# A change to a kernel

A Trainium2 kernel in raw Bass. Each change is traced through the code before it is run; then its result is given, and at the end why.

## The inputs

From the reference program:

~~~python
D_MODEL = 1024
BATCH = 1
SEQ = 256
DEPTH = 2
EPS = 1e-6
NEG_INF = -1e30
HEAD_DIM = 64
ATT_HEADS = 8
ATT_WIDTH = ATT_HEADS * HEAD_DIM
MOBA_BLOCK = 256
MOBA_TOPK = 3
MOBA_Q_CHUNK = 32
ROPE_THETA = 10000.0
CONV_WIDTH = 256
CONV_GROUPS = 4
CONV_KERNEL = 31
GLA_HEADS = 4
GLA_DK = 64
GLA_DV = 64
GLA_KWIDTH = GLA_HEADS * GLA_DK
GLA_VWIDTH = GLA_HEADS * GLA_DV
GLA_GATE_RANK = 16
GLA_TAU = 16.0
GLA_CHUNK = 64
MIX_WIDTH = ATT_WIDTH + CONV_WIDTH + GLA_VWIDTH
IN_WIDTH = 3 * ATT_WIDTH + 2 * CONV_WIDTH + 2 * GLA_KWIDTH + 2 * GLA_VWIDTH + GLA_GATE_RANK
D_FF = 2816
FFN_RES = 0.5
N_MOD = 9
DEPTH_2 = 4
N_MIXERS = 3
MEM_LEN = 256
DA_HEADS = 8
DA_QK_DIM = 64
DA_V_DIM = 2 * DA_QK_DIM
Q_BLOCK = 128
REL_BUCKETS = 32
REL_MAX_DIST = 128
HG_EXPAND = 128
HG_HEADS = D_MODEL // HG_EXPAND
HG_V_DIM = D_MODEL // HG_HEADS
HG_CHUNK = 64
SG_CHUNK = 128
SG_GROUPS = 8
SG_WIDTH = D_MODEL
SG_GROUP_DIM = SG_WIDTH // SG_GROUPS
CA_HEADS = 4
CA_HEAD_DIM = D_MODEL // CA_HEADS
def setup_inputs(seed=0):
    out = dict(first_inputs(seed))
    for name, value in second_inputs(seed + 1).items():
        if name != "x":
            out[name + "_2"] = value
    return out
def setup_inputs(seed=0):
    import zlib
    import numpy as np
    out = dict(_drawn_inputs(seed))
    spreads = {}
    factors = {'ffn1_norm': 2.807,
     'q_norm': 8.0,
     'k_norm': 8.0,
     'conv_b': 2.83,
     'conv_norm_g': 2.887,
     'conv_norm_b': 5.801,
     'gla_gate_b': 5.476,
     'gla_out_norm': 5.093,
     'ffn2_norm': 3.195,
     'norm_cross_2': 8.0,
     'norm_mem_2': 8.0,
     'norm_final_2': 2.819,
     'da_lk1_2': 3.573,
     'da_lk2_2': 6.297,
     'da_subln_2': 3.188,
     'hg_lower_bounds_2': 5.121,
     'hg_onorm_2': 6.033,
     'sg_vnorm_2': 8.0}
    for name, (base, spread) in spreads.items():
        noise = np.random.default_rng([zlib.crc32(name.encode()), seed]).standard_normal(out[name].shape)
        drawn = base * np.exp(spread * noise) if base else spread * noise
        out[name] = __import__('jax').numpy.asarray(drawn.astype(out[name].dtype))
    for name, factor in factors.items():
        out[name] = (out[name] * factor).astype(out[name].dtype)
    return out
~~~

## The kernel

This version passes the check below. Parts that the changes do not touch are left out, as marked.

~~~python
from contextlib import ExitStack
from itertools import chain, cycle
import numpy as np
import concourse.bass as bass
from concourse import mybir
F32 = mybir.dt.float32
F32R = mybir.dt.float32r
I32 = mybir.dt.int32
ALU = mybir.AluOpType
ACT = mybir.ActivationFunctionType
AX = mybir.AxisListType
P = 128
D = 1024
KT = D // P
S = 256
# ... lines 16 to 18 left out
DFF = 2816
STEPS = DFF // 256
# ... lines 21 to 28 left out
ADA_BUFS = 4
# ... lines 30 to 96 left out
class Stage:
    def __init__(self, kind, i=None, gain=None, ready=None, bank=None, mod=None, source=None, free=None,
                 pos=None, reads=None, modnorm=None, units=None, src=None, name=None, l=None, mixer=None,
                 uses=None, ada=None, last=None, gn=None, heads=None, masked=None, pairs=None, tree=None,
# ... lines 101 to 103 left out
        self.i, self.gain, self.ready, self.bank = i, gain, ready, bank
        self.mod, self.source, self.free, self.pos = mod, source, free, pos
        self.reads, self.modnorm, self.units, self.src = reads, modnorm, units, src
        self.name, self.l, self.mixer, self.uses = name, l, mixer, uses
        self.ada, self.last, self.gn, self.heads = ada, last, gn, heads
        self.masked, self.pairs, self.tree, self.rope = masked, pairs, tree, rope
        self.j, self.layer, self.n, self.h, self.early, self.late = j, layer, n, h, early, late
        self.add, self.defer, self.turn, self.then, self.out = add, defer, turn, then, out
# ... lines 112 to 118 left out
class Unit:
    def __init__(self, pos, slot, use, read, what, cols=256, token_major=False, bank=True, b=None):
        self.pos, self.slot, self.use, self.read, self.bank = pos, slot, use, read, bank
        self.what, self.cols, self.token_major = what, cols, token_major
        self.b = slot if b is None else b
class Plan:
# ... lines 125 to 130 left out
    def unit(self, src, size, what, cols=256, token_major=False, bank=True, b=None):
        s = self.slot
        b = s if b is None else b
        u = Unit(len(self.stream), s, self.uses[s], self.reads[b], what, cols, token_major, bank, b)
        self.stream.append((s, self.uses[s], src, size))
        self.uses[s] += 1
        self.reads[b] += bank
        self.slot = (s + 1) % SLOTS
        return u
    def columns(self, w, c0, n, what, token_major=False, cols=256, bank=True):
        view = w.rearrange("(k p) m -> p k m", p=P)
        return [self.unit(view[:, :, c0 + 256 * i:c0 + 256 * i + cols], KT * cols, (what, i), cols, token_major, bank)
                for i in range(n)]
    def column(self, w, c0, what, i, b, token_major=False, cols=256, bank=True):
        view = w.rearrange("(k p) m -> p k m", p=P)
        return self.unit(view[:, :, c0 + 256 * i:c0 + 256 * i + cols], KT * cols, (what, i), cols, token_major, bank, b)
    def banks_beside(self, keys):
        beside = sorted({0, 1, 2, 3} - {u.b for u in keys}, reverse=True)
        first = 1 - beside[1] if beside[1] < 2 else 0
        return chain(beside, cycle((first, 1 - first)))
    def ffn(self, w_in, w_out):
        s = self.slot
        a_view = w_in.rearrange("(k p) m -> p k m", p=P)
        st = Stage(kind="ffn", uses=list(self.uses), reads=list(self.reads), pos=len(self.stream))
        st.slots = [(s + i) % SLOTS for i in range(SLOTS)]
        def ab(j):
            for half in (0, 1):
                c0 = half * DFF + 256 * j
                self.unit(a_view[:, :, c0:c0 + 256], UNIT, None)
        def out(j):
            for t in (2 * j, 2 * j + 1):
                self.unit(w_out[P * t:P * (t + 1), :], D, None, bank=False)
        ab(0)
        self.slot = s
        for j in range(1, STEPS):
            ab(j)
            out(j - 1)
        out(STEPS - 1)
        return st
def build(nc, a, out):
    ctx = ExitStack()
    with ctx:
# ... lines 173 to 206 left out
        ps = ctx.enter_context(nc.psum_tensor("ps", [P, 8, 512], F32))
# ... lines 208 to 230 left out
        ada_acc, ada_raw = work(3584, 4, 256), work(4608, ADA_BUFS, KT, 256)
# ... lines 232 to 274 left out
        q = {n: sem(n) for n in (
            "const_in const_rest mem_in token_in rows_first rows_in misc_in line_out bias_out aux_in "
            "rows_turned misc_turned bias_mm vec_copied tok_turned tok_copied pro_v pro_s c_ready "
            "ada_sum ada_red ada_col "
# ... lines 279 to 286 left out
        ada_landed = [sem(f"ada_landed{i}") for i in range(ADA_BUFS)]
# ... lines 288 to 314 left out
        H_DONE = [LEAD - 1 + sum(H_FILL[:g]) // 2 for g in range(len(H_FILL) + 1)]
        plan = Plan()
        stages = plan.stages
        tally = dict.fromkeys("add defer norm modnorm ffn gn heads masked pairs tree rope project out diff".split(), 0)
# ... lines 319 to 322 left out
        def norm(name, i, ready, bank, mod=None, source=None):
            st = Stage(kind="norm", i=take("norm"), gain=(name, KT * i), ready=ready, bank=bank, mod=mod,
                       source=source, free=last_use[0], pos=len(plan.stream), reads=list(plan.reads),
                       modnorm=take("modnorm", mod is not None))
# ... lines 327 to 331 left out
            stages.append(Stage(kind="project", units=units, src=src, name=name, l=l, free=()))
            return units
        def out_project(w, mod=None, banks=None):
            units = [plan.column(w, 0, "out", n, banks[n] if banks else plan.slot) for n in range(4)]
            last_use[0] = units[-1]
            stages.append(Stage(kind="out", mixer=stages[-1], units=units, mod=mod, i=take("out")))
            return [(read[u.b], u.read + 1) for u in units]
        def ffn(w_in, w_out, mod=None, ada=None):
            st = plan.ffn(w_in, w_out)
            st.i, st.mod, st.ada = take("ffn"), mod, ada
            b = st.slots[1]
            last_use[0] = Unit(0, b, st.uses[b] + STEPS - 1, 0, None)
            stages.append(st)
            return [(q["x_new"], 4 * st.i + p + 1) for p in range(4)]
        stages.append(Stage(kind="prologue"))
        norm("norm_mem_2", 0, [(q["tok_copied"], p + 1) for p in range(4)], 2, source="mem")
        stages.append(Stage(kind="start"))
# ... lines 349 to 355 stand in the diff
                     for n, (name, c0, i, cols) in enumerate(MIX_ORDER)]
            last_use[0] = units[-1]
            stages.append(Stage(kind="mix1", l=l, units=units, last=units[-1], gn=take("gn", 5), heads=take("heads", 8),
                                masked=take("masked", 8), pairs=take("pairs", 4), rope=take("rope", 4),
                                reads=list(plan.reads)))
            mixed = stages[-1]
            ready = out_project(a["mix_w_out"][l], mod=(l, 1), banks=(1, 2, 0, 3))
            mixed.out = stages[-1]
            norm("ffn2_norm", l, ready, 4, mod=(l, 2))
            ready = ffn(a["ffn2_w_in"][l], a["ffn2_w_out"][l], mod=(l, 2), ada=(32, 10 * (2,)) if l == 0 else None)
        for i in range(DEPTH2):
            wkv = a["ca_w_kv_2"][i]
            pos = len(plan.stream)
            keys = plan.columns(wkv, 0, 2, "xk")
            st = norm("norm_mix_2", i, ready, 4)
            st.early, st.add, st.pos = True, take("add"), pos
            keys = project("cross", keys, src="mem")
# ... lines 373 to 412 left out
            ready = out_project(w_out)
            pos = len(plan.stream)
            kunits = plan.columns(wkv, 512, 2, "xk2")
            st = norm("norm_cross_2", i, ready, 4)
# ... lines 417 to 423 left out
            ready = out_project(a["ca_w_o_2"][i])
            out_stage = stages[-1]
            out_stage.then = norm("norm_ffn_2", i, ready, 4)
            out_stage.then.defer, out_stage.then.add = take("defer"), take("add")
            ready = ffn(a["ffn_w_gu_2"][i], a["ffn_w_down_2"][i])
            stages[-1].defer, stages[-1].late = out_stage.then.defer, out_stage.then
        norm("norm_final_2", 0, ready, 2, source="final")
        stages.append(Stage(kind="final"))
        current = None
        for st in stages:
            if st.kind == "norm" and st.source is None:
                current = st.i
            st.h = current
        scaled_norms = [st for st in stages if st.kind == "norm" and st.defer is None]
        for turn, st in enumerate(scaled_norms):
# ... lines 439 to 455 left out
                while at[0] < n_stream and at[0] <= pos + far:
                    s, use, _, size = plan.stream[at[0]]
                    if last.get(s, -1) >= max(pos, 0):
                        return
                    split(s, use, size)
                    last[s] = at[0]
                    at[0] += 1
            return ahead
        def tiles4(v, cols, keep=slice(None)):
            return v.rearrange("p (c t) -> p c t", t=cols)[:, keep, :]
        def gate_parts(j):
            return (ghi[:, :, :], glo[:, :, :]) if j < STEPS - 1 else (fhi[:, 0:2, :], flo[:, 0:2, :])
        def ffn_pos(st, j):
            base = st.pos + 2 + 4 * (j - 1)
            return (st.pos, st.pos + 1, None, None) if j == 0 else (base, base + 1, base + 2, base + 3)
        def Lane_conv_s(l, k):
# ... lines 472 to 480 stand in the diff
            m = st.mixer
            if m.kind == "mix1":
                if k >= 6:
                    return q["gla_lo"], m.l + 1
                return (q["values_lo"], m.pairs + k + 1) if k < 4 else (q["conv_lo"], m.l + 1)
            if m.kind == "hgrn":
                return q["tree_lo"], tree_base(m.tree) + k // 2 + 1
            if m.kind == "sgu":
                return q["sgu_lo"], k // 2 + 1
            return q["values_lo"], m.pairs + k // 2 + 1
        def out_bank(st, n):
            b = st.units[n].b
            if st.mixer.kind == "mix1":
                return 6 if n == 3 else b
            taken = {"diff": (2, 3), "cross": (3,)}.get(st.mixer.kind, ())
            return 5 if n == 0 and b in taken else b
# ... lines 497 to 525 left out
        def _(sp):
            sent = [0]
            def load(semaphore, dst, src):
                sp.dma_start(dst, src).then_inc(semaphore, 16)
            def stream(upto):
                while sent[0] < min(upto, n_stream):
                    s, use, src, size = plan.stream[sent[0]]
                    if use == 0:
                        sp.wait_ge(*((q["tok_turned"], 4), (q["tok_turned"], 8), (q["norm_t"], 8),
                                     (q["line_out"], 16))[s])
                    if use > 0:
                        sp.wait_ge(hi_done[s], use)
                    if use > 0:
                        sp.wait_ge(lo_done[s], use)
                    dst = raw[:, s, 0:size]
                    if size == D:
                        load(landed[s], dst, src)
                    else:
                        load(landed[s], dst.rearrange("p (k m) -> p k m", k=KT), src)
# ... lines 545 to 551 stand in the diff
                view = a["ada_w"][l].rearrange("(k p) m -> p k m", p=P)
                load(ada_landed[u % ADA_BUFS], ada_raw[:, u % ADA_BUFS], view[:, :, 256 * w:256 * (w + 1)])
            for st in stages:
                if st.kind == "prologue":
                    c = a["constants"]
                    load(q["const_in"], con[:, 0:N_FIRST], c[:, 0:N_FIRST])
                    for name in FIRST_ROWS:
                        load_row(load, q["rows_first"], name)
                    load(q["mem_in"], tok_mem, a["mem_2"].rearrange("o (t p) d -> p (o t) d", p=P))
                    for u in range(2):
                        ada(u)
                    for u in range(2, ADA_BUFS):
                        ada(u)
                    load(q["token_in"], tok_x, a["x"].rearrange("o (t p) d -> p (o t) d", p=P))
                    for u in range(4, 6):
                        ada(u)
                    stream(1)
                    for u in range(6, 8):
                        ada(u)
                    stream(2)
                    sp.wait_ge(*PRO.at(0, "line"))
                    load(q["line_out"], line, bias_line[0:8, :])
                elif st.kind == "ffn":
                    stream(st.pos + 2)
                    if st.ada:
                        u, per = st.ada
# ... lines 578 to 584 stand in the diff
                            u += per[j]
                            if (st.i, j) == (0, 6):
                                c = a["constants"]
                                load(q["const_rest"], con[:, N_FIRST:], c[:, N_FIRST:N_RESIDENT])
# ... lines 589 to 594 stand in the diff
                        sp.wait_ge(q["bias_out"], 16)
                        src = bass.AP(tensor=scratch.tensor, offset=scratch.offset + P - 1,
                                      ap=[[8 * 384 - 1, P], [384, 8], [1, S]])
                        load(q["aux_in"], d_bias, src)
                    if st.kind == "sgu":
                        sp.wait_ge(q["ffn_lo"], STEPS * 5 + 1)
                        load(q["aux_in"], s_w, a["sg_w_s_2"][0].rearrange("g t s -> t g s"))
                        load(q["aux_in"], s_bias, a["sg_b_s_2"][0].partition_broadcast(P))
                    if st.kind == "out" and st.mixer.kind == "mix1" and st.mixer.l == 0:
                        sp.wait_ge(q["line_out"], 16)
                        load(q["bias_out"], scratch.rearrange("r h c -> r (h c)"),
                             line.rearrange("(o h) c -> o (h c)", o=1).broadcast_to([P, 8 * 384]))
                    stream(st.units[-1].pos + 1)
                elif st.kind == "final":
                    o = out.rearrange("o (t p) d -> p (o t) d", p=P)
                    for t in range(ST):
                        sp.wait_ge(q["final_c"], 4 * (t + 1))
# ... lines 612 to 628 left out
        def _(act):
# ... lines 630 to 667 left out
            def norm(st):
# ... lines 669 to 672 left out
                for p in range(4):
                    act.wait_ge(*st.ready[p])
                    if st.defer is not None:
# ... lines 676 to 680 left out
                if st.early or st.defer is not None:
# ... lines 682 to 688 left out
                if st.source == "final" or st.defer is not None:
                    return
                if st.free and st.source is None:
                    act.wait_ge(used[st.free.slot], st.free.use + 1)
                hi = mhi if st.source == "mem" else hhi
                for k in range(KT):
                    act.wait_ge(q["norm_t"], 8 * st.turn + k + 1)
                    if st.mod is None:
                        f(hi[:, k, :], norm_x[:, k, :], ACT.Copy).then_inc(q["norm_hi"], 1)
                    else:
                        l, n = st.mod
# ... lines 700 to 703 left out
            def ffn(st):
                A, B, _, O1 = st.slots
                lo0 = STEPS * st.i
                for j in range(STEPS):
                    pa, pb, o0, o1 = ffn_pos(st, j)
                    ahead(pa)
                    if st.defer is not None:
                        act.wait_ge(read[A], st.reads[A] + j + 1)
                        f(silu_a, silu_a, ACT.Silu).then_inc(q["ffn_silu"], 1)
                    else:
                        act.wait_ge(used[A], st.uses[A] + j + 1)
                        if st.reads[B] + j > 0:
                            act.wait_ge(read[B], st.reads[B] + j)
                        f(silu_a, ps[:, A, :], ACT.Silu).then_inc(read[A], 1)
                    ahead(pb)
                    if j:
                        ahead(o1, AHEAD if j < STEPS - 1 else 2)
                    act.wait_ge(read[B], st.reads[B] + j + 1)
                    if j < STEPS - 1 and st.uses[O1] + j > 0:
                        act.wait_ge(used[O1], st.uses[O1] + j)
                    f(gate_parts(j)[0], product, ACT.Copy).then_inc(q["ffn_hi"], 1)
                    if (st.i, j) == (0, 8):
                        rope_tables()
                    if (st.i, j) == (3, 1):
                        f(lam[:, 8:12], lam[:, 4:8], ACT.Exp).then_inc(q["c_ready"], 1)
                    if (st.i, j) == (3, 5):
                        act.wait_ge(*PRO.at(0, "mx_d"))
                        f(lb[:, 8:12, :], lb[:, 4:8, :], ACT.Exp).then_inc(q["c_ready"], 1)
                ahead(ffn_pos(st, STEPS)[3] - 2, 2)
# ... lines 733 to 1030 left out
            run = dict(prologue=prologue, start=start, norm=norm, ffn=ffn, project=project, mix1=mix1, diff=diff,
# ... lines 1032 to 1035 left out
        def _(dve):
# ... lines 1037 to 1050 left out
            def first_columns(st):
# ... lines 1052 to 1054 left out
                ada_pair(0, 0)
# ... lines 1056 to 1073 left out
            def prologue(st):
                first_columns(st)
                ada_pair(2, 1)
# ... lines 1077 to 1122 left out
            def ada_pair(u, s=0):
                for c in range(2):
                    dve.wait_ge(ada_landed[(u + c) % ADA_BUFS], 16 * ((u + c) // ADA_BUFS + 1))
                if reduced[s]:
                    dve.wait_ge(q["ada_red"], reduced[s])
                reduced[s] = u + 2
                for k in range(KT):
                    for c in range(2):
                        w, acc = ada_raw[:, (u + c) % ADA_BUFS, k, :], ada_acc[:, 2 * s + c, :]
                        if k == 0:
                            m = ts(acc, w, silu_c[:, 0:1], None, ALU.mult)
                        else:
                            dve.wait_ge(q["ada_sum"], summed(u) + 2 * k + c - 1)
                            m = stt(acc, w, silu_c[:, k:k + 1], acc, ALU.mult, ALU.add)
                        m.then_inc(q["ada_sum"], 1)
            def ada_columns(u0, u1, batch, bank):
                dve.wait_ge(q["ada_red"], u1)
                for l in range(DEPTH1):
                    a0, a1 = max(2 * u0, 72 * l), min(2 * u1, 72 * (l + 1))
                    if a0 < a1:
                        m = tt(mods[:, a0:a1], ps[:, bank, a0:a1], col(f"ada_b{l}", a0 - 72 * l, a1 - a0), ALU.add)
                m.then_inc(q["ada_col"], 1)
                dve.wait_ge(q["ada_col"], batch)
            def start(st):
                ada_pair(6, 0)
                ahead(-1, 1)
                ada_columns(0, 8, 1, 3)
            def add_up(st):
                for p in range(1, 4 if st.add is not None else 1):
# ... lines 1152 to 1162 left out
            def norm(st):
                i = st.i
                if st.defer is not None:
# ... lines 1166 to 1173 left out
                if st.mod is not None:
                    l, n = st.mod
# ... lines 1176 to 1180 left out
                dve.wait_ge(q["norm_rs"], i + 1)
                hi, lo = (mhi, mlo) if st.source == "mem" else (hhi, hlo)
                def low(k):
                    shift = 0.0
                    if st.mod is not None:
                        c = 72 * l + 24 * n + k
                        shift = mods[:, c:c + 1]
                    dve.wait_ge(q["norm_hi"], 8 * i + k + 1)
                    stt(lo[:, k, :], norm_x[:, k, :], shift, hi[:, k, :].bitcast(F32), ALU.add, ALU.subtract)\
                        .then_inc(q["norm_lo"], 1)
                src = mem if st.source == "mem" else x
                for k in range(KT):
                    g = gain[:, k:k + 1] if st.mod is not None else col(name, at + k)
                    stt(norm_x[:, k, :], src[:, k, :], g, rstd[:, 1, :], ALU.mult, ALU.mult).then_inc(q["norm_t"], 1)
                    if k and st.source != "final":
                        low(k - 1)
# ... lines 1197 to 1202 stand in the diff
                lo0 = STEPS * st.i
                A, B, _, O1 = st.slots
                for j in range(STEPS):
                    pa, pb, o0, o1 = ffn_pos(st, j)
                    ahead(pb if st.defer is None else pa)
                    if st.defer is not None:
                        n = STEPS * st.defer + j
                        dve.wait_ge(used[A], st.uses[A] + j + 1)
                        if j == 0:
                            dve.wait_ge(q["norm_rs"], st.late.i + 1)
                        if st.reads[B] + j > 0:
                            dve.wait_ge(read[B], st.reads[B] + j)
                        root = rstd[:, 1:2, :].broadcast_to([P, 2, S])
                        tt(silu_a, rows2(ps[:, A, :]), root, ALU.mult).then_inc(read[A], 1)
                        ahead(pb)
                        dve.wait_ge(q["ffn_silu"], n + 1)
                        tt(silu_a, silu_a, root, ALU.mult).then_inc(q["ffn_sr"], 1)
                        dve.wait_ge(used[B], st.uses[B] + j + 1)
                        if lo0 + j > 0:
                            dve.wait_ge(q["ffn_lo"], lo0 + j)
                        dve.wait_ge(q["ffn_sr"], n + 1)
                        tt(product, rows2(ps[:, B, :]), silu_a, ALU.mult).then_inc(read[B], 1)
                        ahead(o1 if j else pb + 1, AHEAD if j < STEPS - 1 else 2)
                        dve.wait_ge(q["ffn_hi"], lo0 + j + 1)
                        dve.wait_ge(read[B], st.reads[B] + j + 1)
                        hi, lo = gate_parts(j)
                        tt(lo, product, hi.bitcast(F32), ALU.subtract).then_inc(q["ffn_lo"], 1)
                        continue
                    dve.wait_ge(read[A], st.reads[A] + j + 1)
                    dve.wait_ge(used[B], st.uses[B] + j + 1)
                    if lo0 + j > 0:
                        dve.wait_ge(q["ffn_lo"], lo0 + j)
                    tt(product, silu_a, rows2(ps[:, B, :]), ALU.mult).then_inc(read[B], 1)
                    ahead(o1 if j else pb + 1, AHEAD if j < STEPS - 1 else 2)
# ... lines 1237 to 1243 stand in the diff
                    if (st.i, j) == (0, 4):
                        turned_angle("sin", turned_sin, 0.0)
                    if (st.i, j) == (0, 6):
                        turned_angle("cos", turned_cos, 0.25)
                    if (st.i, j) == (3, 2):
                        lambdas()
                    if (st.i, j) == (3, 4):
                        bounds_spread()
                    if (st.i, j) == (3, 6):
                        lower_bounds()
# ... lines 1254 to 1260 stand in the diff
                    if 4 * st.i > 0:
                        dve.wait_ge(q["x_new"], 4 * st.i)
                    ts(scale_out[:, :], mods[:, c:c + 8], 0.5, None, ALU.mult).then_inc(q["ffn_scale"], 1)
                    dve.wait_ge(q["ffn_scale"], st.i + 1)
                for p in range(4):
                    if p < 3:
                        dve.wait_ge(q["ffn_out"], 3 * st.i + p + 1)
                    else:
                        dve.wait_ge(used[B], st.uses[B] + STEPS + 1)
                    if st.mod:
                        for t in range(2):
                            k = 2 * p + t
                            m = stt(x[:, k, :], ps[:, 4 + p, 256 * t:256 * t + 256], scale_out[:, k:k + 1], x[:, k, :],
                                    ALU.mult, ALU.add)
                    else:
                        m = tt(x[:, 2 * p:2 * p + 2, :], x[:, 2 * p:2 * p + 2, :], rows2(ps[:, 4 + p, :]), ALU.add)
                    m.then_inc(q["x_new"], 1)
                ahead(ffn_pos(st, STEPS)[3] - 2, 2)
            def outp(st):
                for n, u in enumerate(st.units):
# ... lines 1281 to 1284 left out
                    if st.mod:
                        l, k3 = st.mod
# ... lines 1287 to 1326 left out
            def up(tree, L, Q, K, F):
# ... lines 1328 to 1332 left out
                elif L > 1:
# ... lines 1334 to 1337 left out
                    first = fv[:, :, 0, 0:1].broadcast_to([P, n, m])
                    second = fv[:, :, 1, 0:1].broadcast_to([P, n, m])
                    tt(qv[:, :, 1, :], qv[:, :, 1, :], first, ALU.mult).then_inc(q["level_up"], 1)
# ... lines 1341 to 1743 left out
            run = dict(prologue=prologue, start=start, norm=norm, ffn=ffn, project=project, mix1=mix1, diff=diff,
# ... lines 1745 to 1748 left out
        def _(pe):
# ... lines 1750 to 1756 left out
            def product(dst, w, xh, xl, first, last):
                wh, wl = w
                mm(dst, wh, xh, start=first, stop=False)
# ... lines 1760 to 1775 left out
            def unit(u, src, h, extra=()):
                weights(u)
                if u.read > 0:
                    pe.wait_ge(read[u.b], u.read)
                for e in extra:
                    pe.wait_ge(*e)
                if src == "mem":
                    pe.wait_ge(q["norm_lo"], 8)
                xh, xl = h_parts(src)
                th, tl = tiles(u.slot, u.cols)
                if src == "h" and not u.token_major and u.cols == 2 * P:
                    both(u.b, th, tl, h).then_inc(used[u.slot], 1)
                    return
                for m in range(u.cols // P if not u.token_major else ST):
                    for k in range(KT):
                        if src == "h" and h is not None and m == 0:
                            pe.wait_ge(q["norm_lo"], 8 * h + k + 1)
                        c = slice(P * m, P * m + P)
                        dst = ps[:, u.b, 256 * m:256 * m + 256]
                        if u.token_major:
                            first, last = k == 0, k == KT - 1
                            mm(dst, xh[:, k, c], th[:, k, :], start=first, stop=False)
                            mm(dst, xh[:, k, c], tl[:, k, :], start=False, stop=False)
                            o = mm(dst, xl[:, k, c], th[:, k, :], start=False, stop=last)
# ... lines 1800 to 1807 stand in the diff
                        dst = ps[:, bank, at:at + 1] if isinstance(u, int) else ps[:, bank, bass.ds(at, 1)]
                        o = mm(dst, ada_acc[:, 2 * s + c, P * t:P * t + P], ones[:, 0:1], start=True, stop=True)
                o.then_inc(q["ada_red"], 2)
            def ada_direct(u, bank):
                pe.wait_ge(ada_landed[u % ADA_BUFS], 16 * (u // ADA_BUFS + 1))
                for t in range(2):
                    dst = ps[:, bank, 2 * u + t:2 * u + t + 1]
                    for k in range(KT):
                        o = mm(dst, ada_raw[:, u % ADA_BUFS, k, P * t:P * t + P], silu_c[:, k:k + 1], start=k == 0,
                               stop=k == KT - 1)
                o.then_inc(q["ada_red"], 1)
            def turn_tokens(n, tok):
                for p in range(4):
                    if n:
                        pe.wait_ge(q["tok_copied"], p + 1)
                    for kk in range(2):
                        for t in range(ST):
# ... lines 1825 to 1828 left out
            def prologue(st):
# ... lines 1830 to 1832 left out
                pe.wait_ge(q["mem_in"], 16)
                turn_tokens(0, tok_mem)
                n_rows = sum(2 if r in ("q_norm", "k_norm", "gla_out_norm") else 1 for r in ROWS) - len(FIRST_ROWS)
                pe.wait_ge(q["rows_in"], 16 * n_rows)
                pe.wait_ge(*PRO.at(0, "vec"))
                for t in range(1, 4):
                    o = turn(ps[:, 0, 128 * t:128 * t + VEC_COLS[t]], rows[0:VEC_COLS[t], t, :])
                o.then_inc(q["rows_turned"], 1)
                pe.wait_ge(q["misc_in"], 16 * 8)
                for n in range(4):
                    turn(ps[:, 1, 32 * n:32 * n + CONV_K], conv_rows[0:CONV_K, n // 2, P * (n % 2):P * (n % 2) + P])
                turn(ps[0:BUCKETS, 1, 128:136], bias_rows[0:8, :]).then_inc(q["misc_turned"], 1)
            def start(st):
                pe.wait_ge(*PRO.at(0, "cols"))
                mm(ps[0:8, 0, 0:384], bias_cols[0:BUCKETS + 1, :], bucket[0:BUCKETS + 1, :], start=True,
                   stop=True).then_inc(q["misc_turned"], 1)
                ada_pair(0, 0, 3)
# ... lines 1850 to 1856 stand in the diff
                    return
                if st.bank < SLOTS:
                    if st.reads[st.bank] > 0:
                        pe.wait_ge(read[st.bank], st.reads[st.bank])
                if st.add is not None:
                    pe.wait_ge(q["norm_add"], 3 * st.add + 3)
                    for k in range(2):
                        o = mm(ps[:, st.bank, 0:S], ones, norm_x[:, k, :], start=k == 0, stop=k == 1)
                for p in range(4 if st.add is None else 0):
                    pe.wait_ge(q["norm_sq"], 4 * st.i + p + 1)
                    for k in (2 * p, 2 * p + 1):
                        o = mm(ps[:, st.bank, 0:S], ones, norm_x[:, k, :], start=k == 0, stop=k == KT - 1)
# ... lines 1869 to 1874 stand in the diff
                lo0 = STEPS * st.i
                def weights_of(slot, n):
                    pe.wait_ge(hi_done[slot], U[slot] + n + 1)
                    pe.wait_ge(lo_done[slot], U[slot] + n + 1)
                def ab(slot, n, first=False):
                    weights_of(slot, n)
                    if not (isinstance(n, int) and R[slot] + n == 0):
                        pe.wait_ge(read[slot], R[slot] + n)
                    th, tl = tiles(slot)
                    hi, lo = (hhi, hlo) if st.defer is None else (fhi, flo)
                    if first:
                        both(slot, th, tl, st.h, (hi, lo)).then_inc(used[slot], 1)
                        return
                    for m in range(2):
                        for k in range(KT):
                            c = slice(P * m, P * m + P)
                            o = product(ps[:, slot, 256 * m:256 * m + 256], (th[:, k, c], tl[:, k, c]), hi[:, k, :],
                                        lo[:, k, :], k == 0, k == KT - 1)
                    o.then_inc(used[slot], 1)
                def outs(n, first=False):
                    pe.wait_ge(q["ffn_lo"], n + (lo0 + 1))
                    for t, slot in enumerate((O0, O1)):
                        weights_of(slot, n)
                        for m in range(KT):
                            w = (whi[:, slot, P * m:P * m + P], wlo[:, slot, P * m:P * m + P])
                            dst = ps[:, 4 + m // 2, 256 * (m % 2):256 * (m % 2) + 256]
                            for i, (a_, b_) in enumerate(((w[0], ghi), (w[0], glo), (w[1], ghi))):
                                o = mm(dst, a_, b_[:, t, :], start=first and t == 0 and i == 0 and m % 2 == 0,
                                       stop=False, skip_group_check=True)
                        o.then_inc(used[slot], 1)
                ab(A, 0, first=True)
                if st.defer is not None:
                    norm(st.late, True)
                ab(B, 0)
                def step(n, first=False):
                    ab(A, n + 1)
                    ab(B, n + 1)
                    outs(n, first)
                u0, per = st.ada or (0, 10 * (0,))
                for n in range(2):
                    step(n, n == 0)
                    for c in range(per[n] // 2):
                        ada_pair(u0 + sum(per[:n]) + 2 * c, c, O1)
# ... lines 1918 to 1924 stand in the diff
                    weights_of(slot, STEPS)
                for m in range(KT):
                    dst = ps[:, 4 + m // 2, 256 * (m % 2):256 * (m % 2) + 256]
                    for t, slot in enumerate((A, B)):
                        w = (whi[:, slot, P * m:P * m + P], wlo[:, slot, P * m:P * m + P])
                        for i, (a_, b_) in enumerate(((w[0], last_hi), (w[0], last_lo), (w[1], last_hi))):
                            o = mm(dst, a_, b_[:, t, :], start=False, stop=t == 1 and i == 2 and m % 2 == 1,
                                   skip_group_check=True)
                        if m == KT - 1:
# ... lines 1934 to 1939 stand in the diff
                    if n == 0 and st.late:
                        norm(st.late, True)
            def group_sum(g, bank, src, what):
                pe.wait_ge(q["gn_sq"], g + 1)
                mm(ps[:, bank, :], what, src, start=True, stop=True).then_inc(q["gn_ss"], 1)
            def level(tree, L, Q, K, heads, dst, part):
                base = UPS * tree
                if L:
                    pe.wait_ge(q["level_up"], base + (1 if L == 1 else 3 * L - 3))
                for h in range(heads):
                    rows_, tile = part(h)
                    d = dst(h, L)
                    if L == LEVELS - 1:
                        o = mm(d[:, 0:P], K[rows_, tile, 0:P], Q[rows_, tile, P:S], start=True, stop=True)
                        continue
                    for t in range(ST):
                        c = slice(P * t, P * t + P)
# ... lines 1957 to 1961 left out
            def mix1(st):
# ... lines 1963 to 2041 left out
                    mm(ps[:, 4, :], block, (conv_acc, conv_sq)[n], start=True, stop=True).then_inc(q["conv_mm"], 1)
                ORDER = (0, 1, 2, 3, 6, 7, 4, 5)
                def out(n, *ks):
                    u = outs[n]
                    if ks[0] == ORDER[0]:
                        weights(u)
                        if u.read > 0:
                            pe.wait_ge(read[u.b], u.read)
                    th, tl = tiles(u.slot)
                    bank = out_bank(st.out, n)
                    for k in ks:
                        pe.wait_ge(*mixer_tile(st.out, k))
                        for i, (w, x_) in enumerate(((th, fhi), (th, flo), (tl, fhi))):
                            for m in range(2):
                                o = mm(ps[:, bank, 256 * m:256 * m + 256], w[:, k, P * m:P * m + P], x_[:, k, :],
                                       start=k == ORDER[0] and i == 0 and m == 0,
                                       stop=k == ORDER[-1] and i == 2 and m == 1, skip_group_check=True)
                    if ks[-1] == ORDER[-1]:
                        o.then_inc(used[u.slot], 1)
                for n in range(3):
                    unit(us[n], "h", st.h)
                half(us[3], "h", 0)
                gates()
                half(us[3], "h", 1)
                half(us[4], "h", 0)
                head_sum(0)
                half(us[4], "h", 1)
                half(us[5], "h", 0)
                head_sum(1)
                rope(0)
                half(us[5], "h", 1)
                pe.wait_ge(q["gn_out"], st.gn + 1)
                half(us[6], "h", 0)
                head_sum(2)
                rope(1)
                half(us[6], "h", 1)
                pe.wait_ge(q["gn_out"], st.gn + 2)
                half(us[7], "h", 0)
                head_sum(3)
                rope(2)
                scores(0)
# ... lines 2083 to 2145 left out
            def half(u, src, m):
# ... lines 2147 to 2156 left out
                for k in range(KT):
                    first, last = k == 0, k == KT - 1
                    if u.token_major:
                        mm(dst, xh[:, k, c], th[:, k, :], start=first, stop=False)
                        mm(dst, xh[:, k, c], tl[:, k, :], start=False, stop=False)
                        o = mm(dst, xl[:, k, c], th[:, k, :], start=False, stop=last)
                    else:
                        o = product(dst, (th[:, k, c], tl[:, k, c]), xh[:, k, :], xl[:, k, :], first, last)
                if m == 1:
                    o.then_inc(used[u.slot], 1)
            def diff(st):
# ... lines 2168 to 2191 left out
                for u, src in us[:LEAD]:
                    unit(u, src, st.h)
# ... lines 2194 to 2212 left out
                unit(*us[LEAD + 10], st.h)
            def hgrn(st):
# ... lines 2215 to 2233 left out
                for u, src in us[:LEAD]:
                    unit(u, src, st.h)
# ... lines 2236 to 2267 left out
            def sgu(st):
# ... lines 2269 to 2286 left out
                for n, u in enumerate(us):
                    unit(u, "h" if n < 8 else "mem", st.h)
# ... lines 2289 to 2343 left out
            run = dict(prologue=prologue, start=start, norm=norm, ffn=ffn, project=project, mix1=mix1, diff=diff,
# ... lines 2345 to 2361 left out
~~~

## The check

Each version is built for the chip and then run in the instruction-level simulator with its race detector on. The run must end, and the outputs must be finite and agree with the reference within bounds. A version can fail by a data race, a semaphore race, a deadlock, NaN or inf, wrong values, a read of memory that it has not written, or a refusal by the build. The simulator fills memory that was never written with NaN and refuses most reads of bytes that still belong to an earlier tile.

## Change 1, to the kernel above

~~~diff
--- before.py
+++ after.py
@@ -349,7 +349,7 @@
         ready = [(q["tok_copied"], p + 5) for p in range(4)]
         for l in range(DEPTH1):
             norm("ffn1_norm", l, ready, 2, mod=(l, 0))
-            ready = ffn(a["ffn1_w_in"][l], a["ffn1_w_out"][l], mod=(l, 0), ada=((8, (4, 4) + 8 * (2,)), (52, 10 * (2,)))[l])
+            ready = ffn(a["ffn1_w_in"][l], a["ffn1_w_out"][l], mod=(l, 0), ada=((8, 11 * (2,)), (52, 10 * (2,)))[l])
             norm("mix_norm", l, ready, 2, mod=(l, 1))
             w = a["mix_w_in"][l]
             units = [plan.column(w, c0, name, i, n % 3, token_major=name in ("mv", "c_v"), cols=cols, bank=name not in ("mq", "mk"))
@@ -472,9 +472,9 @@
             return q["conv_s"], 4 * l + k
         def tree_base(n):
             return n
-        ADA_BY_PE = (4, 6)
-        def summed(u):
-            return 8 * (u if isinstance(u, int) and u <= ADA_BY_PE[0] else u - ADA_BY_PE[1] + ADA_BY_PE[0])
+        ADA_BY_PE = (4, 5, 30, 31)
+        def summed(u, first=None):
+            return 8 * (u - sum(w < (u if first is None else first) for w in ADA_BY_PE))
         SG_V = SG_T = 4
         MIX_F = (0, 20)
         def mixer_tile(st, k):
@@ -545,7 +545,7 @@
                     sent[0] += 1
             def ada(u):
                 l, w = divmod(u, ADA_UNITS)
-                if ADA_BUFS + ADA_BY_PE[0] <= u < ADA_BUFS + ADA_BY_PE[1]:
+                if u - ADA_BUFS in ADA_BY_PE:
                     sp.wait_ge(q["ada_red"], u - ADA_BUFS + 1)
                 elif u >= ADA_BUFS:
                     sp.wait_ge(q["ada_sum"], summed(2 * ((u - ADA_BUFS) // 2) + 2))
@@ -578,7 +578,7 @@
                         stream(st.pos + 2 + 4)
                         if st.i:
                             sp.wait_ge(q["norm_lo"], 8 * (st.h + 1))
-                        for j in range(STEPS - 1):
+                        for j in range(len(per)):
                             stream(st.pos + 2 + 4 * min(j + 1, STEPS - 1))
                             for n in range(per[j]):
                                 ada(u + n)
@@ -589,6 +589,9 @@
                                 sp.wait_ge(q["pro_s"], 1)
                                 load(q["const_rest"], gate_w[112:128, :, :], a["gla_gate_w"].rearrange("l r c -> r l c"))
                     stream(st.pos + 2 + 4 * (STEPS - 1) + 2)
+                    if st.i == 0:
+                        ada(30)
+                        ada(31)
                 elif st.kind in ("project", "mix1", "hgrn", "out", "diff", "sgu"):
                     if st.kind == "diff":
                         sp.wait_ge(q["ffn_lo"], STEPS * (3 + st.layer) + 1)
@@ -1197,6 +1200,8 @@
                 if st.source == "final":
                     return
                 low(KT - 1)
+                if st.mod == (0, 1):
+                    ada_columns(28, 32, 3, 3)
                 if i:
                     ahead(st.pos)
             def ffn(st):
@@ -1237,7 +1242,7 @@
                     dve.wait_ge(q["ffn_hi"], lo0 + j + 1)
                     hi, lo = gate_parts(j)
                     tt(lo, product, hi.bitcast(F32), ALU.subtract).then_inc(q["ffn_lo"], 1)
-                    if st.ada and j < STEPS - 1:
+                    if st.ada and j < len(st.ada[1]):
                         u0, per = st.ada
                         for n in range(per[j] // 2):
                             ada_pair(u0 + sum(per[:j]) + 2 * n, n)
@@ -1254,7 +1259,7 @@
                 ahead(ffn_pos(st, STEPS)[3] - 2, 1)
                 if st.ada:
                     u0, per = st.ada
-                    ada_columns(u0, u0 + sum(per), st.i + 2, O1)
+                    ada_columns(u0, u0 + sum(per[:STEPS - 1]), 2 if st.i == 0 else st.i + 3, O1)
                 if st.mod:
                     l, n = st.mod
                     c = 72 * l + 8 * (3 * n + 2)
@@ -1800,8 +1805,8 @@
                         else:
                             o = product(dst, (th[:, k, c], tl[:, k, c]), xh[:, k, :], xl[:, k, :], k == 0, k == KT - 1)
                 o.then_inc(used[u.slot], 1)
-            def ada_pair(u, s, bank):
-                pe.wait_ge(q["ada_sum"], summed(u + 2))
+            def ada_pair(u, s, bank, first=None):
+                pe.wait_ge(q["ada_sum"], summed(u + 2, first))
                 for c in range(2):
                     for t in range(2):
                         at = 2 * (u + c) + t
@@ -1850,7 +1855,7 @@
                 pe.wait_ge(q["token_in"], 16)
                 turn_tokens(1, tok_x)
                 ada_pair(2, 1, 3)
-                for u in range(*ADA_BY_PE):
+                for u in ADA_BY_PE[:2]:
                     ada_direct(u, 3)
             def norm(st, late=False):
                 if (st.early or st.defer is not None) and not late:
@@ -1869,6 +1874,9 @@
                 o.then_inc(q["norm_ss"], 1)
                 if st.i == 1:
                     ada_pair(6, 0, 3)
+                if st.mod == (0, 1):
+                    for u in ADA_BY_PE[2:]:
+                        ada_direct(u, 3)
             def ffn(st):
                 U, R = st.uses, st.reads
                 A, B, O0, O1 = st.slots
@@ -1918,7 +1926,7 @@
                 with pe.Fori(2, STEPS - 1) as n:
                     step(n)
                     if st.ada:
-                        ada_pair(u0 + per[0] + per[1] - 4 + 2 * n, 0, O1)
+                        ada_pair(u0 + per[0] + per[1] - 4 + 2 * n, 0, O1, u0)
                 pe.wait_ge(q["ffn_lo"], lo0 + STEPS)
                 last_hi, last_lo = gate_parts(STEPS - 1)
                 for slot in (A, B):
@@ -1934,6 +1942,8 @@
                             o.then_inc(used[slot], 1)
                     if m in (1, 3, 5):
                         o.then_inc(q["ffn_out"], 1)
+                if len(per) == STEPS:
+                    ada_pair(u0 + sum(per[:-1]), 0, O1)
             def project(st):
                 for n, u in enumerate(st.units):
                     unit(u, st.src, st.h, st.free if n == 0 else ())
~~~

### Trace

1. The hunks in order.
 - Stage list: `ada` of the first FFN goes from `(8, (4, 4) + 8 * (2,))` (units 8..31) to `(8, 11 * (2,))` (units 8..29).
 - `ADA_BY_PE` becomes `(4, 5, 30, 31)`, and `summed` counts the skipped units, with an optional `first`.
 - SP `ada(u)`: the `ada_red` wait now applies where `u - ADA_BUFS in ADA_BY_PE`.
 - SP ffn: the loop runs `len(per)` trips, and `ada(30)`, `ada(31)` follow the last stream when `st.i == 0`.
 - DVE norm with mod (0,1): `ada_columns(28, 32, 3, 3)` reads bank 3 and writes `mods`.
 - DVE ffn: pairs run for `j < len(st.ada[1])`; `ada_columns` covers `sum(per[:STEPS - 1])` and has new batch numbers.
 - PE `ada_pair` takes `first`; the direct loop in `start` uses `ADA_BY_PE[:2]`; norm (0,1) does directs 30 and 31 into bank 3.
 - PE ffn: `u0` is passed as `first` in the Fori, and `ada_pair(u0 + sum(per[:-1]), 0, O1)` comes after the final output matmuls when `len(per) == STEPS`.

2. `STEPS` = 2816 // 256 = 11. Is every unit covered? Pairs 0, 2 and 6, directs 4 and 5, FFN pairs 8, 10, ..., 28, directs 30 and 31, then 32..51 and 52..71. All 72 are covered once.

3. Does `summed` match the increments? Each DVE pair adds 16 to `ada_sum`, or 8 per unit. `summed(2)` = 16, `summed(4)` = 32, `summed(6)` = 8*(6-2) = 32, `summed(8)` = 48. After pair 28, 28 units are summed: 224, and `summed(30)` = 8*(30-2) = 224. `summed(32)` = 8*(32-4) = 224, the base for pair 32. In the Fori, `u` = 8+2+2-4+2n = 8+2n, so n=2 gives 12 and n=9 gives 26. With `first=8` two units are subtracted: for u=26 the wait is 8*(28-2) = 208, which is the count after pair 26. With `first` 32 or 52 four are subtracted, which is right. The counts close.

4. Can SP overwrite a raw buffer in use? For u=8 and 9 the waits are `ada_red` 5 and 6. For u=30, u-4=26 and the wait is `summed(28)` = 208, after pair 26 has read buffer 2. For u=32 the wait is 224, after pair 28. For u=34 and 35 the waits are `ada_red` 31 and 32. `ada_red` counts 2, 4, 5, 6, 8, then by twos to 28, 30 after pair 28, then 31 and 32 from the directs. Direct 30 waits for `ada_landed[2]` at 16*8 = 128, and its buffer has eight loads (2, 6, ..., 30). This closes.

5. Is there a deadlock from using only accumulator set 0? At DVE step j, pair 8+2j waits `ada_red` >= 8+2j. The PE supplies it after `outs(j-1)`, which needs `ffn_lo` of step j-1 and split output weights. DVE's `ahead(o1 ...)` precedes its pair in step j, and `ab` for step j was already waited through `used[B]`. Step 0 needs 8, given by `ada_pair(6, 0, 3)` in norm 1. The last trip needs 28, given by PE n=9. SP at j=10 has streamed through st.pos+41; `ada(28)` waits `ada_sum` 192, reached at DVE step 8, and the last two weight units 42 and 43 follow. DVE reaches its step-10 work without needing anything SP holds behind a later pair. No cycle appears.

6. Are the modulation columns ready? Unit u gives columns 2u and 2u+1. Batch 2 gives columns 16..55, which holds the FFN gate 16..23 and all of mod (0,1), 24..47. Columns 56..63, the tail written by units 28..31, are first needed by ffn2's norm, after `ada_columns(28, 32, 3, 3)`. The batches are 1, 2, 3, then 4 for `st.i` = 1 and 5 for `st.i` = 2, so each DVE wait equals its own completed count.

7. Do all four tail units land in the bank that DVE reads? The first FFN begins the stream at slot 0, so A, B, O0, O1 = 0, 1, 2, 3. Pair 28 writes `ps[:, 3, 56:60]` and directs 30 and 31 write `ps[:, 3, 60:64]`. DVE reads bank 3, columns 56..63. The `start=True` matmuls clear written bits over the bank but keep data, as the Trainium skill's PSUM page states, so earlier columns survive.

8. Is bank 3 safe while the first batch is read? DVE, after its loop, runs `ada_columns(8, 28, 2, O1)`. It waits `ada_red` >= 28, already true after the PE's n=9 trip, and then `tt` reads `ps[:, 3, 16:56]`. The PE, after the last output matmuls, runs `ada_pair(28, 0, O1)`, which waits only for `ada_sum` >= 224 and writes `ps[:, 3, 56:60]`. DVE raises `ada_sum` to 224 in step 10, before it reaches `ada_columns`. So that wait does not put the write after the read, and the read's wait for 28 does not put it after pair 28, which would need 30.

9. Does something else order them? The PE's earlier waits there are `ffn_lo` and the split weights of A and B. DVE raises that `ffn_lo` before the read, and its step-10 `ahead` covers the weights. The PE waits on neither `ada_col` nor `x_new` before pair 28. In the old version `ada_columns(8, 32, ...)` waited for `ada_red` 32, the last writer of the bank, so this overlap is new. The columns are disjoint, so the values are right. However, the bank and all four quadrants are the same, and the Trainium skill's PSUM page says that TensorE writing while VectorE reads one bank × quadrant is a collision even at disjoint columns, and that guarding must be by bank.

10. How near are they in time? Pair 28's sixteen chained DVE ops run beside the PE's 48 output matmuls, so the PE may be at the `ada_sum` wait when 224 arrives. DVE then passes only an `ahead` of at most a little splitting before its read. Overlap is possible, though not certain.

11. Directs 30 and 31 follow the norm's matmuls, whose `norm_sq` waits stand behind the updated `x`. DVE made `x_new` after the batch-2 read, so those writes are ordered after it. DVE's new read in the norm waits for `ada_red` 32 and covers all four units. It stands after `low(KT - 1)`, so mix1 on the PE may start; whether an early mix1 matmul writes bank 3 lies in lines left out.

12. Is the SBUF accumulator safe? Pair 32 on set 0 waits `reduced[0]` = 30, which pair 28's PE reduction supplies. That closes.

13. Weighing: counts, loads, columns and progress all close. The one fault in printed lines is the unordered PE write of pair 28 against DVE's batch-2 read in bank 3. It touches disjoint bytes, so it is fatal only through the bank rule. The likely first failure is a PSUM bank conflict there; a pass remains possible if the detector compares bytes only or the two miss each other in time.

Verdict before the run: it fails with a data race (chance of passing: 42 in 100).

### Result

The version failed with a data race.

~~~text
PsumBankConflict: PSUM bank conflict (core 0): DVE READ(ps) and the earlier PE WRITE(ps) both use PSUM bank 3, partitions 0-31, and nothing orders them: the earlier instruction is PE instruction #1730 and engine DVE is only synchronized with PE instructions through #1678.
Prior Instruction I-11792 :  PE Matmult out=[dt.float32@ps_set+1595:[[4096, 128], [1, 1]]] in=[dt.float32@con_set+128:[[1923, 128], [1, 1]], dt.float32@work_set+3968:[[12860, 128], [1, 128]]] start_tensor_calc=True stop_tensor_calc=True tile_size=(128, 128) tile_position=(0, 0)  update:S[ada_red]+=2
Current Instruction I-6079 : DVE TensorTensor wait:S[ada_red]>=28 out=[dt.float32@mods_set+16:[[144, 128], [1, 40]]] in=[dt.float32@ps_set+1552:[[4096, 128], [1, 40]], dt.float32@vec_set+40:[[380, 128], [1, 40]]] op=AluOpType.add  update:S[ada_col]++1
~~~

## Trying a fix

Steps 8 and 9 found this fault. PE #1730, with `update:S[ada_red]+=2`, belongs to `ada_pair(28, 0, O1)`, writing column 59 of bank 3; the DVE read is batch 2, 40 columns from 16, waiting for `ada_red` 28. A repair must put that write after the read; `ada_col` 2 marks the read's end.

~~~diff
--- before.py
+++ after.py
@@ -1944,4 +1944,5 @@
                         o.then_inc(q["ffn_out"], 1)
                 if len(per) == STEPS:
+                    pe.wait_ge(q["ada_col"], 2)
                     ada_pair(u0 + sum(per[:-1]), 0, O1)
             def project(st):
~~~

The PE now writes unit 28's columns only after batch 2 has been read. That read needs `ada_red` 28, raised in the PE's n=9 trip, so no cycle forms. Batch 3 raises `ada_col` only after `ada_red` 32, hence after the new wait. What remains is batch 3's read in the norm against an early mix1 write to bank 3; the printed first units use banks 0 to 2, and later ones likely need splits that follow the read. Chance of passing: 80 in 100.

The patched version passed the check.

The pass confirms that the order from batch 2's read to pair 28's write removes the conflict; the patched version was not run on a chip. It cures the fault and keeps the change, giving up only the overlap of that write with the read. "A repair must put that write after the read" is too strict: restoring `sum(per)` in `ada_columns` would make DVE wait for `ada_red` 30 instead. The forecast's "later ones likely need splits" guesses at left-out lines.

## Why change 1 failed

TensorE writes and VectorE reads of PSUM have to be ordered by bank × quadrant, not by column, as the Trainium skill's PSUM page states. Before the change the batch read waited for the bank's last writer, unit 31, so its count covered every write. On a chip (not run) an overlap in time would raise `PSUM_COLLISION` and can give wrong data, as that page states.

The trace in hindsight. The forecast was right. Steps 8 and 9 decided it, and they hold. The result settles the doubt in step 13 that the detector might compare "bytes only": it goes by bank and partitions. Steps 10 and 13 argued from timing, while the message says "nothing orders them". Step 11 rested on left-out lines for early mix1 writes to bank 3. The patched version leaves the norm's read in bank 3 as it was and passed, so the check found no conflict there, though the printed lines alone do not show what orders it.

To carry over. When a batch read of PSUM is narrowed to fewer units, while a later matmul still writes the rest into the same bank, check that a wait orders that write against the read: disjoint columns do not help, since the rule goes by bank × quadrant.
